# A change to a kernel

A Trainium2 kernel in raw Bass. Each change is traced through the code before it is run; then its result is given, and at the end why.

## The inputs

From the reference program:

~~~python
D_MODEL = 1024
BATCH = 1
SEQ = 512
DEPTH = 1
DEC_BATCH = 8
DEC_SEQ = 4
PAST_LEN = 1024
PAGE_SIZE = 128
GLA_HEADS = 4
GLA_DK = 64
GLA_DV = 128
GLA_GATE_RANK = 16
GLA_TAU = 16.0
GLA_CHUNK = 16
GLA_WIDTH = GLA_HEADS * GLA_DV
NSA_HEADS = 8
NSA_KV_GROUPS = 2
NSA_REP = NSA_HEADS // NSA_KV_GROUPS
NSA_DH = 64
NSA_WIDTH = NSA_HEADS * NSA_DH
KV_WIDTH = NSA_KV_GROUPS * NSA_DH
CMP_STRIDE = 16
CMP_LEN = 2 * CMP_STRIDE
SEL_BLOCK = 64
SEL_PER = SEL_BLOCK // CMP_STRIDE
SEL_TOP_N = 16
WINDOW = 512
Q_BLOCK = 64
D_FF = 2816
CONV_W = 3
RMS_EPS = 1e-6
BIG = 1e30
IN_SIZES = (GLA_HEADS * GLA_DK, GLA_HEADS * GLA_DK, GLA_WIDTH, GLA_GATE_RANK, GLA_WIDTH,
            NSA_WIDTH, KV_WIDTH, KV_WIDTH, KV_WIDTH, KV_WIDTH, KV_WIDTH, KV_WIDTH, 3 * NSA_HEADS)
D_IN = sum(IN_SIZES)
kernel_name = "hymba_gla_nsa_convffn_step"
~~~

The reference program's inputs, by name, type and shape:

~~~text
x_prompt: float32 [1, 512, 1024]
x_sample: float32 [8, 4, 1024]
cache_kv: float32 [1, 80, 128, 4, 2, 64]
cache_win: float32 [1, 8, 512, 2, 2, 64]
state_gla: float32 [1, 8, 4, 64, 128]
state_conv: float32 [1, 8, 2, 2816]
page_table: int32 [8, 8]
c_prompt: float32 [1, 1024]
c_sample: float32 [8, 1024]
norm1: float32 [1, 1024]
norm2: float32 [1, 1024]
w_ada: float32 [1, 1024, 6144]
b_ada: float32 [1, 6144]
w_in: float32 [1, 1024, 2856]
w_gla_a: float32 [1, 16, 256]
b_gla_a: float32 [1, 256]
gla_norm: float32 [1, 512]
q_norm: float32 [1, 64]
kc_norm: float32 [1, 64]
ks_norm: float32 [1, 64]
kw_norm: float32 [1, 64]
w_ck: float32 [1, 32, 64, 64]
w_cv: float32 [1, 32, 64, 64]
nsa_norm: float32 [1, 512]
w_out: float32 [1, 1024, 1024]
w_up: float32 [1, 1024, 2816]
w_gate: float32 [1, 1024, 2816]
conv_w: float32 [1, 3, 2816]
conv_b: float32 [1, 2816]
w_down: float32 [1, 2816, 1024]
~~~

## The kernel

This version passes the check below. Parts that the changes do not touch are left out, as marked.

~~~python
from contextlib import ExitStack
import numpy as np
import concourse.bass as bass
from concourse import mybir
F32 = mybir.dt.float32
I32 = mybir.dt.int32
F32R = mybir.dt.float32r
ALU = mybir.AluOpType
ACT = mybir.ActivationFunctionType
AX = mybir.AxisListType
P = 128
D = 1024
KD = D // P
SEQ = 512
NB = 8
TS = 4
NS = NB * TS
# ... lines 18 to 20 left out
TOK = SEQ + NS
HALF = TOK // 2
QT = SEQ // P
TILES = QT + 1
ROWS = [P] * QT + [NS]
# ... lines 26 to 32 left out
G = 2
R = 4
# ... lines 35 to 41 left out
DF = 2816
FT = DF // P
EPS = 1e-6
# ... lines 45 to 51 stand in the diff
ZW = Z_NG + 3 * G * R
PTW = 1664
STREAM = ([("a", n) for n in range(4)]
          + [("w", 0, 512), ("w", C_GA, 528), ("w", C_GV, 512),
# ... lines 56 to 59 left out
def projection_units():
    units = []
    for n, item in enumerate(STREAM):
        if item[0] == "a":
            continue
        c0, width = item[1], item[2]
        if c0 == 0:
            units += [("f", n, ("gqk", j), P * j, P) for j in range(4)]
        elif c0 == C_GA:
            units += [("f", n, ("ga", 0), 0, 16)] + [("f", n, ("gr", j), 16 + P * j, P) for j in range(4)]
        else:
# ... lines 71 to 82 stand in the diff
        cols[name] = (at, at + width)
        at += width
    return cols, at
CC, CW = constant_columns()
def constants():
    c = np.zeros((P, CW), np.float32)
    def put(name, a):
        a = np.asarray(a, np.float32)
        c[:a.shape[0], CC[name][0]:CC[name][0] + a.shape[1]] = a
    slope = 2.0 ** -np.arange(1, G * R + 1)
    p = np.arange(P)[:, None]
    put("ident", np.eye(P))
    gap = (SEQ - P + p) - np.arange(SEQ)[None]
    put("dist", np.where(gap >= 0, gap, 1000 * BIG))
    t = P * np.arange(QT)[None, :, None] + p[:, :, None]
    e = CST * np.arange(32)[None, None] + CMP - 1
    ok = (t >= e) & (np.arange(32) < NCP)
    put("cbias", np.where(ok[:, :, None], slope[None, None, :, None] * (t - e)[:, :, None], BIG).reshape(P, -1))
# ... lines 101 to 103 left out
    put("tri16", tri / TAU)
    b, s = np.arange(NS) // TS, np.arange(NS) % TS
    stri = (b[:, None] == b[None]) & (s[:, None] <= s[None])
    put("stri", stri)
    put("stri16", stri / TAU)
    put("pair", np.arange(P)[:, None] // 64 == np.arange(P)[None] // 64)
    row, turn_seq = np.arange(PR) % NS, np.arange(PR) // NS
    rs, rt = slope[row // TS][:, None], (row % TS)[:, None]
    put("sbias", rs * (PAST + rt - np.arange(PAST)[None]))
    col = np.arange(NS)
    its = SPT * np.arange(TURNS)[None, :, None] + turn_seq[:, None, None]
    seen = (col[None, None] // TS == its) & (col % TS <= rt[:, :, None])
    put("nbias", np.where(seen, rs[:, :, None] * (rt[:, :, None] - col % TS), BIG).reshape(PR, -1))
    d = WIN + rt - np.arange(WIN)[None]
    put("wbias", np.where(d <= WIN, rs * d, BIG))
    put("dcbias", rs * (PAST + rt - (CST * np.arange(NCS)[None] + CMP - 1)))
    g = np.arange(PR) // (R * TS)
    put("group", (g[:, None] == g[None]) & (row[:, None] % TS == row[None] % TS))
# ... lines 122 to 128 stand in the diff
    def __init__(self, eng, sem):
        self.eng, self.sem, self.base, self.n, self.i, self.per = eng, sem, 0, 0, None, 0
    def mark(self, ins):
        ins.then_inc(self.sem, 1)
        self.n += 1
    def settle(self):
        at = self.base + self.n
        self.eng.wait_ge(self.sem, at if self.i is None else self.i * self.per + at)
# ... lines 137 to 144 left out
def hybrid_layer(nc, A, out, cst):
    scr_gate = nc.dram_tensor("scr_gate", (SPT, G * R, TS, 3, TURNS), F32, kind="Internal").ap()
    with ExitStack() as ctx:
        def sb(name, shape, dt=F32):
            return ctx.enter_context(nc.sbuf_tensor(name, shape, dt))
        def sem(name):
            return ctx.enter_context(nc.semaphore(name))
        ctx.enter_context(nc.allow_non_contiguous_dma(reason="small gathers of gates and scalars"))
        twin = [ctx.enter_context(nc.psum_tensor(f"bank{n}", [P, 2, 512], F32)) for n in ("01", "23", "47", "56")]
        bank = [twin[n][:, h, :] for n, h in ((0, 0), (0, 1), (1, 0), (1, 1), (2, 0), (3, 0), (3, 1), (2, 1))]
# ... lines 155 to 165 left out
        with ExitStack() as scope:
            feat, ring, z, gr, qk, room, cs = [scope.enter_context(nc.sbuf_tensor(n, sh, F32)) for n, sh in shapes.items()]
# ... lines 168 to 185 left out
        def at(a, *shape, rows=P):
            n = 1
            for s in shape:
                n *= s
            v = room[0:rows, a:a + n]
            if len(shape) == 2:
                return v.rearrange("p (a b) -> p a b", b=shape[1])
            if len(shape) == 3:
                return v.rearrange("p (a b c) -> p a b c", b=shape[1], c=shape[2])
            return v
        def const(name, rows=P):
            return cs[0:rows, CC[name][0]:CC[name][1]]
# ... lines 198 to 204 left out
        ident, eps = const("ident"), const("eps")
        zf = z[:, :, :].rearrange("p a b -> p (a b)")
        rf = ring[:, :, :].rearrange("p a b -> p (a b)")
        cond, cexp = at(0, P, rows=SEQS * KD), at(1024, P, rows=SEQS * KD)
        frows = qk[0:20, :, :].rearrange("p a b -> p (a b)")[:, 0:DF]
        rows = at(9984, P, rows=74)
# ... lines 211 to 216 stand in the diff
        gqk = at(3328, 4, TOK)
        gaT = at(5504, TOK, rows=16)
        la, lt = at(6048, TILES, 256), at(7328, TILES, 256)
# ... lines 220 to 227 left out
        S = at(0, 2, DV)
# ... lines 229 to 244 left out
        ones = at(18432, P)
# ... lines 246 to 288 left out
        def down_tile(s, k):
            c = k // KD
            low, high = down_part(s, c)
            w = slice((k - PARTS[c][0]) * P, (k - PARTS[c][0] + 1) * P)
            return low[:, w], high[:, w]
        ld_cond, ld_rows, ld_const, ld_consts, ld_x, ld_frows, ld_small = map(
            sem, ("ld_cond", "ld_rows", "ld_const", "ld_consts", "ld_x", "ld_frows", "ld_small"))
        ld_place = [sem(f"ld_place{n}") for n in range(4)]
        cols_t, cols_ok, cexp_ok, csil_ok, cT_t, cT_ok, conv_t, conv_ok = map(
# ... lines 298 to 305 stand in the diff
        la_out, la_ok, lal_ok, lag_ok, b_out, dl_ok, ex_ok, glaq_ok = map(
            sem, ("la_out", "la_ok", "lal_ok", "lag_ok", "b_out", "dl_ok", "ex_ok", "glaq_ok"))
        dec_ok, keyc_ok, att_out, att_ok, o_out, o_ok = map(
            sem, ("dec_ok", "keyc_ok", "att_out", "att_ok", "o_out", "o_ok"))
        ld_s0, vm_ok, sg_out, sg_ok = map(sem, ("ld_s0", "vm_ok", "sg_out", "sg_ok"))
        gla_over, ld_wk, ld_wv = map(sem, ("gla_over", "ld_wk", "ld_wv"))
        st, st_y = sem("st"), sem("st_y")
        st_gla, st_gate = sem("st_gla"), sem("st_gate")
        cmp_pe, cmp_dve, cmp_act = map(sem, ("cmp_pe", "cmp_dve", "cmp_act"))
        cs_out, cs_ok, ce_ok, cp_ok, cpt_out, cpt_ok = map(
# ... lines 316 to 328 stand in the diff
        ld_d = [[sem(f"ld_d{k}{c}") for c in range(3)] for k in range(2)]
        w_high_ok, w_split, u_high_ok, u_split, d_high_ok, d_split = map(
            sem, ("w_high_ok", "w_split", "u_high_ok", "u_split", "d_high_ok", "d_split"))
        fh_ok, fl_ok, ah_ok, al_ok = map(sem, ("fh_ok", "fl_ok", "ah_ok", "al_ok"))
        y_ok, res_ok, a_ok = [[sem(f"{n}_ok{k}") for k in range(2)] for n in ("y", "res", "a")]
        y_out, yt_out = map(sem, ("y_out", "yt_out"))
        u_out, cv_ok, cvd_ok, gel_ok = map(sem, ("u_out", "cv_ok", "cvd_ok", "gel_ok"))
        ut_t, ut_ok = sem("ut_t"), sem("ut_ok")
        dve_steps, act_steps = sem("dve_steps"), sem("act_steps")
        ATT = [(r, br, t, g) for r in range(R) for br in range(2) for t in range(QT) for g in range(G)]
# ... lines 339 to 341 left out
            return (td_ok, sum(on_dve)) if on_dve[u] else (ta_ok, u + 1 - sum(on_dve))
        def pt_home(u):
            r, br, t, g = ATT[u]
            first = pt[br][g][:, t * P:(t + 1) * P]
            return bass.AP(tensor=first.tensor, offset=first.offset, ap=[first.ap[0], [384, t + 1], [1, P]])
        DONE = []
        done_a = done_u = done_s = 0
        for n, item in enumerate(STREAM):
# ... lines 350 to 356 stand in the diff
            return (fe_ok, 4 * turn + k // 2 + 1) if k % 2 else (feat_ok, 6 * turn + k // 2 + 1)
        def ada_bank(m):
            return bank[(4 if m < 4 else 2) + m % 2]
        def ada_rows(m):
            return arow[(0 if m < 4 else 2) + m % 2]
        def stream_slot(n):
            p = PLACE[n]
            return ring[:, p, :] if p < 2 else zf[:, (p - 2) * SLOT:(p - 1) * SLOT]
# ... lines 365 to 368 left out
        def unit_home(unit):
            kind, _, (name, j), _, width = unit
            if kind == "t":
                return z[0:ROWS[j], j, name:name + width]
# ... lines 373 to 394 left out
        def _(sp):
# ... lines 396 to 398 left out
            sp.dma_start(cond[KD:SEQS * KD, :], A["c_sample"].rearrange("s (k p) -> (s k) p", p=P)).then_inc(ld_cond, 16)
            sp.dma_start(cs[:, 0:FIRST], cst[:, 0:FIRST]).then_inc(ld_const, 16)
# ... lines 401 to 411 left out
            for n, item in enumerate(STREAM):
                former = [m for m in range(n) if PLACE[m] == PLACE[n]]
                if former:
                    sp.wait_ge(*DONE[former[-1]])
                c0, width = (item[1] * 512, 512) if item[0] == "a" else item[1:]
                sp.dma_start(stream_slot(n)[:, 0:KD * width].rearrange("p (k n) -> p k n", k=KD),
                             (w_ada if item[0] == "a" else w_in)[:, :, c0:c0 + width]).then_inc(loaded(n)[0], 16)
# ... lines 419 to 421 left out
                if n == 5:
# ... lines 423 to 432 left out
                    sp.dma_start(cs[:, FIRST:CW], cst[:, FIRST:CW]).then_inc(ld_consts, 16)
            sp.wait_ge(*DONE[-2])
# ... lines 435 to 466 left out
            sp.wait_ge(*DONE[-1])
            sp.wait_ge(st_gla, 32)
            for b in range(NB):
                load_keys(b)
                if b == 4:
                    sp.wait_ge(st, 16 * 12)
                    sp.wait_ge(mx_ok, KD)
                    sp.wait_ge(mgs_ok, 1)
# ... lines 475 to 531 left out
        def _(pool):
# ... lines 533 to 535 left out
            pool.wait_ge(feat_ok, 6)
# ... lines 537 to 540 left out
            for b in range(NB // 2):
                pool.tensor_scalar(vm[0][:, b, :], z[0:NS, QT, 0:H * DV], const("seqmask", NS)[:, b:b + 1], None,
                                   ALU.mult).then_inc(vm_ok, 1)
            pool.wait_ge(sg_out, 2)
            for b in range(NB // 2):
                pool.tensor_scalar(vm[1][:, b, :], z[0:NS, QT, 0:H * DV],
                                   const("seqmask", NS)[:, NB // 2 + b:NB // 2 + b + 1], None,
                                   ALU.mult).then_inc(vm_ok, 1)
            pool.wait_ge(o_ok, 2 * QT)
            pool.dma_start(out[6].rearrange("l b (p hh) d e -> (l b hh d) p e", p=2), S).then_inc(st_gla, 16)
            pool.wait_ge(gla_over, 1)
# ... lines 552 to 558 stand in the diff
                                       ALU.mult).then_inc(hb_ok, 1)
            pool.wait_ge(gate_ok, 1)
            for b in range(NB):
# ... lines 562 to 597 left out
        def _(pe):
# ... lines 599 to 604 left out
            flip(bank[1][:, 0:KD * SEQS], cexp, KD * SEQS).then_inc(cT_t, 1)
            def norm_columns(turn, first, last):
                for k in range(first, last):
                    if k == 5 or k == 6:
                        pe.wait_ge(mod_ok, k - 2)
# ... lines 610 to 620 left out
            def ada_group(m):
                n = STREAM.index(("a", m))
                pe.wait_ge(*loaded(n))
                w = stream_slot(n)[:, 0:KD * 512].rearrange("p (k n) -> p k n", k=KD)
                if m == 4:
                    pe.wait_ge(unit_act, EARLY // 2)
                    pe.wait_ge(unit_dve, EARLY // 2)
                if m >= 2:
                    pe.wait_ge(mod_ok, m - 1)
                for k in range(KD):
                    band = slice((k % 4) * BAND, (k % 4 + 1) * BAND)
                    last = pe.matmul(ada_bank(m)[band, :], cT[:, k, :], w[:, k, :],
                                     start=(k < 4), stop=(k >= 4), skip_group_check=True)
                last.then_inc(ada_out, 1)
            def ada_flip(m):
# ... lines 636 to 642 stand in the diff
                pe.wait_ge(*loaded(n))
                item = STREAM[n]
                w = stream_slot(n)[:, 0:KD * item[2]].rearrange("p (k n) -> p k n", k=KD)
# ... lines 646 to 652 stand in the diff
                                         w[:, k, 0:width], start=(k == 0), stop=(k == KD - 1))
                else:
                    for k in range(KD):
# ... lines 656 to 670 stand in the diff
            ada_flip(0)
            norm_transposes(0)
            for m in (2, 3):
# ... lines 674 to 679 left out
            for u in range(EARLY):
                unit_product(u)
                if u == 2:
                    pe.wait_ge(ld_frows, 48)
# ... lines 684 to 689 stand in the diff
            pe.wait_ge(ld_small, 80)
            pe.wait_ge(samp_ok, 2)
            pe.wait_ge(ld_consts, 16)
            for t in range(TILES):
                dst = bank[4 + t // 2][0:ROWS[t], (t % 2) * 256:(t % 2 + 1) * 256]
                pe.matmul(dst, gaT[:, t * P:t * P + ROWS[t]], wga[:, :], start=True, stop=False)
                last = pe.matmul(dst, const("tri", 1)[:, 0:ROWS[t]], bga[:, :], start=False, stop=True)
# ... lines 697 to 702 stand in the diff
                for t in range(QT):
                    pe.matmul(bank[4 + p][:, t * P:(t + 1) * P], la[:, t, p * P:(p + 1) * P], const("tri16"),
                              start=True, stop=True)
                last = pe.matmul(bank[6][:, p * NS:(p + 1) * NS], la[0:NS, QT, p * P:(p + 1) * P],
                                 const("stri16", NS), start=True, stop=True)
            last.then_inc(b_out, 1)
# ... lines 709 to 714 stand in the diff
                t, p, u = step // 2, step % 2, step % 2
                pe.wait_ge(keyc_ok, step + 1)
                for hh in range(2):
                    part = slice(hh * DK, (hh + 1) * DK)
                    for c in range(NCH):
                        pe.matmul(bank[4 + hh][:, c * CH:(c + 1) * CH], keyc[u][part, c, :],
                                  qe[part, p, t * P + c * CH:t * P + (c + 1) * CH], start=True, stop=True)
# ... lines 722 to 729 stand in the diff
                pe.wait_ge(att_ok, step + 1)
                if step >= 1:
                    pe.wait_ge(o_ok, step)
                for hh in range(2):
                    part, head = slice(hh * DK, (hh + 1) * DK), 2 * p + hh
                    v = z[:, t, head * DV:(head + 1) * DV]
                    dst = bank[6 + hh][:, 0:P]
                    pe.matmul(dst, att[:, u, hh, :], v, start=True, stop=(t == 0))
                    if t:
                        pe.matmul(dst, qg[part, p, t * P:(t + 1) * P], S[part, p, :], start=False, stop=True)
                for hh in range(2):
                    part, head = slice(hh * DK, (hh + 1) * DK), 2 * p + hh
# ... lines 742 to 744 left out
            for h in range(H):
                p, part = h // 2, slice((h % 2) * DK, (h % 2 + 1) * DK)
# ... lines 747 to 755 left out
            for h in range(H):
# ... lines 757 to 759 left out
                for b in range(NB):
                    last = pe.matmul(bank[4 + h % 2][:, p * NS + b * TS:p * NS + (b + 1) * TS], s0[part, b, p, :],
                                     qg[part, p, SEQ + b * TS:SEQ + (b + 1) * TS],
                                     start=False, stop=(b == NB - 1), skip_group_check=True)
# ... lines 764 to 770 left out
            for half in range(2):
                pe.wait_ge(vm_ok, NB // 2 * (half + 1))
                if half:
                    pe.wait_ge(sg_ok, 4)
                for h in range(H):
                    p, part = h // 2, slice((h % 2) * DK, (h % 2 + 1) * DK)
# ... lines 777 to 782 stand in the diff
            ada_flip(11)
            pe.wait_ge(gla_over, 1)
            pe.wait_ge(unit_act, 15)
            pe.wait_ge(unit_dve, 14)
# ... lines 787 to 795 left out
            for j, c in enumerate((Z_KC, Z_VC, Z_KS, Z_KW)):
# ... lines 797 to 805 left out
            pe.wait_ge(mod_ok, 12)
# ... lines 807 to 813 left out
            def fold(dst, raw):
# ... lines 815 to 823 left out
            for n, (kv, b) in enumerate(((1, 6), (0, 4))):
                pe.wait_ge(cmp_dve, n + 1)
                fold(lambda part: bank[b][part, 0:NCP], lambda g, h: praw[:, kv, g, h:h + NCP]).then_inc(cmp_pe, 1)
# ... lines 827 to 829 left out
            pe.matmul(bank[6][:, 0:NCP], const("pair"), ksq[:, 0:NCP], start=True, stop=True).then_inc(cmp_pe, 1)
# ... lines 831 to 870 left out
            def block_values(r):
                if r >= 2:
                    pe.wait_ge(osq_ok, r - 1)
# ... lines 874 to 876 left out
            def values(r, br):
# ... lines 878 to 881 left out
                for k in range(QT):
                    for g in range(G):
                        last = pe.matmul(bank[6 + r % 2][g * DH:(g + 1) * DH, k * P:SEQ],
                                         z[:, k, v0 + g * DH:v0 + (g + 1) * DH],
                                         pt[br][g][:, k * 384 + k * P:k * 384 + SEQ],
                                         start=False, stop=(br == 1 and k == QT - 1), skip_group_check=True)
                last.then_inc(pv_out, 1)
            scores(0)
            scores(1)
            for n in range(NU // 2):
# ... lines 892 to 894 left out
                if n % 8 == 0:
                    block_values(n // 8)
# ... lines 897 to 903 stand in the diff
            for r in range(R):
                last = pe.matmul(bank[4][:, :], ones, osq[r], start=(r == 0), stop=(r == R - 1))
            last.then_inc(ss_out, 1)
            pe.wait_ge(ov_ok, R)
            pe.wait_ge(s_ok, NU)
            for k, n in enumerate((2, 3, 5, 6)):
                for t in range(QT):
                    last = flip(bank[n][:, t * P:(t + 1) * P], z[:, t, k * P:(k + 1) * P])
                last.then_inc(mg_t, 1)
# ... lines 913 to 919 stand in the diff
                if w == 0:
                    pe.wait_ge(ld_k[slot][0], 64 * (q // 2 + 1))
                elif w == 3:
# ... lines 923 to 925 left out
                elif p >= PIECES + 2:
# ... lines 927 to 931 left out
            def band(s):
                return slice(s * NS, (s + 1) * NS)
            def sample_turn(u, following):
# ... lines 935 to 944 left out
                else:
                    pe.wait_ge(mx_ok, H)
                    pe.wait_ge(orr_ok, 1)
                    pe.wait_ge(mgs_ok, 1)
# ... lines 949 to 978 left out
                pe.matmul(bank[4][0:PR, 128:128 + NCS], const("group", PR), pc, start=True, stop=True).then_inc(da_pe, 1)
# ... lines 980 to 1023 left out
            pe.wait_ge(mxq_ok, 1)
# ... lines 1025 to 1098 left out
        def _(act_eng):
# ... lines 1100 to 1112 left out
            def norm(turn):
                first = 3 * KD * turn
                a.wait_ge(feat_ok, 6 * turn + 1)
                for k in range(1, KD, 2):
                    a.wait_ge(xn_t, 9 * turn + k + 1 + (k > 4))
                    a.activation(feat[:, k, 0:SEQ], norm_bank(k)[:, :], ACT.Identity, bias=mod[:, first + k, 0:1],
# ... lines 1119 to 1121 left out
            norm_roots(0)
            norm(0)
            def unit_out_of_bank(n):
# ... lines 1125 to 1132 stand in the diff
                steps.link(a.activation(v, la[0:rows_, tiles, :], ACT.Abs))
# ... lines 1134 to 1139 stand in the diff
                                   (ebl, bT[:, :, P - 1:SEQ:P], 1.0), (efac, efac, 1.0),
                                   (ebs, tail[:, :, TS - 1::TS], 1.0)):
                last = a.activation(dst, src, ACT.Exp, scale=sign)
            last.then_inc(ex_ok, 1)
            a.wait_ge(glaq_ok, 1)
            def decays(step):
                t, p, u = step // 2, step % 2, step % 2
                if step >= 2:
                    a.wait_ge(keyc_ok, step - 1)
# ... lines 1149 to 1155 left out
            unit_out_of_bank(EARLY + 2)
            for step in range(2 * QT):
                if step + 2 < 2 * QT:
# ... lines 1159 to 1164 stand in the diff
            a.wait_ge(unit_dve, 14)
            for t in range(TILES):
                m = ROWS[t]
# ... lines 1168 to 1170 left out
                for j, c in enumerate((Z_KS, Z_KW)):
# ... lines 1172 to 1177 left out
            for r in range(R):
                a.wait_ge(q_t, r + 1)
                a.activation(qT[:, r, 0:SEQ], bank[4 + r][:, :], ACT.Copy, scale=qgain[:, 0:1]).then_inc(qT_ok, 1)
# ... lines 1181 to 1207 left out
            def transposed(n):
                for u in (2 * n, 2 * n + 1):
# ... lines 1210 to 1213 left out
                    if u >= 16 and (u % 8) < 4:
                        a.wait_ge(pv_out, u // 8 - 1)
                    a.activation(pt_home(u), bank[4 + u % 2][:, 0:(t + 1) * P].rearrange("p (k c) -> p k c", c=P),
                                 ACT.Copy).then_inc(ta_ok, 1)
            def out_squares(r):
                a.wait_ge(ov_ok, r + 1)
                a.activation(osq[r], bank[6 + r % 2][:, :], ACT.Square).then_inc(osq_ok, 1)
# ... lines 1221 to 1228 left out
            a.wait_ge(ss_out, 1)
            root(orr, bank[4][:, :], 1.0 / (G * R * DH)).then_inc(orr_ok, 1)
            def rounded_features(turn, first, last):
                for k in range(first, min(last, KD)):
                    a.wait_ge(*(normed(1, k) if turn else (mx_ok, k + 1)))
                    a.activation(rounded(qk[:, k, 0:SEQ]), feat[:, k, 0:SEQ], ACT.Copy).then_inc(fh_ok, 1)
                if last > KD:
                    a.wait_ge(*((feat_ok, 12) if turn else (mx_ok, KD + 2)))
                    a.activation(rounded(qk[:, :, SEQ:TOK]), feat[:, :, SEQ:TOK], ACT.Copy).then_inc(fh_ok, 1)
            def piece(p):
                a.wait_ge(dt_out, p + 1)
                a.activation(piece_home(p), bank[piece_bank(p)][:, :], ACT.Copy).then_inc(dt_act, 1)
            def sample_turn(u, following):
# ... lines 1242 to 1255 left out
                a.activation(dpt[:, 0:8, :].rearrange("p (a k) n -> p a (k n)", a=2), wide[:, :, :], ACT.Copy).then_inc(da_act, 1)
                pieces(22, PIECES)
            a.wait_ge(pv_out, 2 * R)
# ... lines 1259 to 1269 left out
            for n in range(KD):
                a.wait_ge(ld_w[n % 2], 48 * (n // 2 + 1))
                behind(a, y_out, n - 1)
                a.activation(rounded(w_high[n % 2]), w_raw[n % 2], ACT.Copy).then_inc(w_high_ok, 1)
            def rounded_up(n):
                for j in range(2):
                    a.wait_ge(ld_u[n % 2][j], 16 * (n // 2 + 1))
                    a.activation(rounded(u_high[n % 2][j]), u_low[n % 2][j], ACT.Copy).then_inc(u_high_ok, 1)
# ... lines 1278 to 1299 left out
            def rounded_act(n):
                a.wait_ge(a_ok[n % 2], n // 2 + 1)
                a.activation(rounded(act_high(n)), act[:, n, :], ACT.Copy).then_inc(ah_ok, 1)
            def rounded_down(n):
                for c in range(3):
                    low, high = down_part(n % 2, c)
                    a.wait_ge(ld_d[n % 2][c], 16 * (n // 2 + 1))
                    a.activation(rounded(high), low, ACT.Copy).then_inc(d_high_ok, 1)
# ... lines 1308 to 1318 left out
        def _(v):
# ... lines 1320 to 1334 left out
            v.tensor_copy(cT[:, :, 0:SEQS],
                          bank[1][:, 0:KD * SEQS].rearrange("p (s k) -> p k s", k=KD)).then_inc(cT_ok, 1)
# ... lines 1337 to 1341 left out
            def norm(turn):
                first = 3 * KD * turn
                v.wait_ge(mod_ok, 4 if turn == 0 else 12)
# ... lines 1345 to 1347 left out
                for k in range(0, KD, 2):
                    v.wait_ge(xn_t, 9 * turn + k + 1 + (k > 4))
                    v.tensor_scalar(feat[:, k, 0:SEQ], norm_bank(k)[:, :], gain[:, k, 0:1], mod[:, first + k, 0:1],
                                    ALU.mult, ALU.add).then_inc(feat_ok, 1)
                v.wait_ge(xn_t, 9 * turn + 6)
                src = bank[6][:, 0:KD * NS].rearrange("p (k b t) -> p k b t", k=KD, t=TS)
                dst = per_seq(feat[:, :, SEQ:TOK])
                v.tensor_tensor(dst, src, spread(gain[:, :, 1:SEQS], TS), ALU.mult).then_inc(feat_ok, 1)
                v.wait_ge(feat_ok, 6 * turn + 5)
                v.tensor_tensor(dst, dst, spread(mod[:, first:first + KD, 1:SEQS], TS), ALU.add).then_inc(feat_ok, 1)
            def ada_row_out(m):
                v.wait_ge(ada_out, m + 1)
                v.tensor_copy(ada_rows(m), ada_bank(m)[:, :]).then_inc(ada_row, 1)
            def mod_group(m):
                v.wait_ge(ada_t, m + 1)
                v.tensor_tensor(mod[:, 4 * m:4 * m + 4, :],
                                ada_bank(m)[:, 0:4 * SEQS].rearrange("p (e c) -> p e c", c=SEQS),
                                spread(cols[:, 16 + 4 * m:20 + 4 * m], SEQS), ALU.add).then_inc(mod_ok, 1)
            def unit_out_of_bank(n):
                home = unit_home(UNITS[n])
                v.wait_ge(unit_out, n + 1)
                v.tensor_copy(home, unit_bank(n)[0:home.shape[0], 0:home.shape[-1]]).then_inc(unit_dve, 1)
# ... lines 1370 to 1376 left out
            for n in range(1, EARLY, 2):
                unit_out_of_bank(n)
# ... lines 1379 to 1385 stand in the diff
                if n == 9:
                    v.wait_ge(samp_out, 2)
                    v.tensor_copy(gaT[:, SEQ:TOK], bank[6][0:16, 0:NS])
                    v.tensor_copy(gr[:, :, SEQ:TOK],
                                  bank[6][:, NS:5 * NS].rearrange("p (j n) -> p j n", j=4)).then_inc(samp_ok, 1)
# ... lines 1391 to 1396 left out
            for j, (m, tiles) in enumerate(((P, slice(0, QT)), (NS, slice(QT, TILES)))):
# ... lines 1398 to 1427 left out
            def chunk_keys(step):
                t, p, u = step // 2, step % 2, step % 2
                v.wait_ge(dec_ok, step + 1)
# ... lines 1431 to 1437 left out
            for step in range(2 * QT):
                t, p, u = step // 2, step % 2, step % 2
                v.wait_ge(att_out, step + 1)
# ... lines 1441 to 1445 left out
                v.wait_ge(o_out, step + 1)
# ... lines 1447 to 1492 left out
            for t in range(TILES):
                m = ROWS[t]
                src = z[0:m, t, Z_Q:Z_KC].rearrange("p (g r d) -> p g r d", g=G, r=R)
                dst = qn[0:m, t, :].rearrange("p (r g d) -> p g r d", g=G, r=R)
                rs = sq[0:m, t, 0:8].rearrange("p (g r) -> p g r", g=G)
                v.tensor_tensor(dst, src, spread(rs, DH), ALU.mult).then_inc(qn_ok, 1)
# ... lines 1499 to 1559 left out
            def block_weights(t):
# ... lines 1561 to 1575 left out
                steps.mark(v.tensor_tensor(s, s, among(const("cmask")[:, t * 32:(t + 1) * 32], G * R), ALU.mult))
# ... lines 1577 to 1585 left out
                              bank[4 + t % 2][:, 0:2 * P].rearrange("p (g n) -> p g n", g=2)).then_inc(cpt_ok, 1)
            def biased(n):
                for u in (2 * n, 2 * n + 1):
# ... lines 1589 to 1595 stand in the diff
                                           ALU.add, ALU.min, smn[:, u % 8:u % 8 + 1]).then_inc(s_ok, 1)
            def gated(n):
                r, br, t, _ = ATT[2 * n]
# ... lines 1599 to 1606 left out
            def transposed(n):
                for u in (2 * n, 2 * n + 1):
# ... lines 1609 to 1612 left out
                    if u >= 16:
                        v.wait_ge(pv_out, u // 8 - 1)
                    v.tensor_copy(pt_home(u), bank[4 + u % 2][:, 0:(t + 1) * P].rearrange("p (k c) -> p k c", c=P)).then_inc(td_ok, 1)
            def out_columns(r):
                v.wait_ge(pv_out, 2 * r + 2)
                v.tensor_scalar(feat[:, H + r, 0:SEQ], bank[6 + r % 2][:, :], cols[:, 70 + r:71 + r], None,
                                ALU.mult).then_inc(ov_ok, 1)
# ... lines 1620 to 1628 left out
            for k, n in enumerate((2, 3, 5, 6)):
                v.wait_ge(mg_t, k + 1)
                v.tensor_tensor(feat[:, k, 0:SEQ], bank[n][:, :], gr[:, k, 0:SEQ], ALU.mult).then_inc(mx_ok, 1)
            v.wait_ge(orr_ok, 1)
# ... lines 1633 to 1639 stand in the diff
            link(v.memset(qbd, 0.0))
            v.wait_ge(ld_g, 16)
            def queries(u):
                for g in range(G):
                    part = slice(g * DH, (g + 1) * DH)
# ... lines 1645 to 1651 left out
            def raw_output(u):
                for g in range(G):
                    part, first = slice(g * DH, (g + 1) * DH), SEQ + u * SPT * TS
                    src = bank[u][part, 0:P].rearrange("p (s g r t) -> p s g r t", s=SPT, g=G, r=R)[:, :, g, :, :]
                    last = v.tensor_copy(feat[part, H:KD, first:first + SPT * TS].rearrange("p r (s t) -> p s r t", s=SPT), src)
                return last
            def sample_turn(u, following):
# ... lines 1659 to 1661 left out
                v.tensor_tensor(dwin[:, 0:WIN], bank[7][0:PR, :], const("wbias", PR), ALU.add).then_inc(da_dve, 1)
# ... lines 1663 to 1712 left out
                mine = gdec[:, :, u:u + 1]
# ... lines 1714 to 1741 left out
            v.tensor_tensor(sqs, feat[:, H:KD, SEQ:TOK], feat[:, H:KD, SEQ:TOK], ALU.mult).then_inc(mxq_ok, 1)
            link(v.tensor_tensor(feat[:, H:KD, SEQ:TOK], feat[:, H:KD, SEQ:TOK], spread(cols[:, 66 + H:66 + KD], NS), ALU.mult))
            v.wait_ge(mx_act, TILES + 3)
            v.tensor_tensor(feat[:, H:KD, SEQ:TOK], feat[:, H:KD, SEQ:TOK], among(ors, R), ALU.mult).then_inc(mx_ok, 2)
            def residual(first):
                gate = (2 + 3 * first) * KD
                for n in range(KD):
# ... lines 1749 to 1753 left out
                    v.tensor_tensor(per_seq(yT[:, s, SEQ:TOK]), per_seq(span[s][:, SEQ:TOK]),
                                    spread(m[:, 1:SEQS], TS), ALU.mult).then_inc(y_ok[s], 1)
# ... lines 1756 to 1821 left out
~~~

## The check

Each version is built for the chip and then run in the instruction-level simulator with its race detector on. The run must end, and the outputs must be finite and agree with the reference within bounds. A version can fail by a data race, a semaphore race, a deadlock, NaN or inf, wrong values, a read of memory that it has not written, or a refusal by the build. The simulator fills memory that was never written with NaN and refuses most reads of bytes that still belong to an earlier tile.

## Change 1, to the kernel above

~~~diff
--- before.py
+++ after.py
@@ -45,7 +45,7 @@
 BIG = 1e30
 SEQS = 1 + NB
 BAND = 32
-FIRST = P + 1 + SEQS
+FIRST = P + 1 + BAND
 TAU = 16.0
 C_GQ, C_GV, C_GA, C_GR, C_NQ, C_KC, C_END = 0, 512, 1024, 1040, 1552, 2064, 2856
 Z_GV, Z_Q, Z_KC, Z_VC, Z_KS, Z_VS, Z_KW, Z_VW, Z_NG = 0, 512, 1024, 1152, 1280, 1408, 1536, 1664, 1792
@@ -71,12 +71,12 @@
             z = 0 if c0 == C_GV else Z_Q + c0 - C_NQ
             units += [("t", n, (z, t), 0, width) for t in range(TILES)]
     return units
-LATE = 144
+LATE = 176
 UNITS = projection_units()
 EARLY = 14
 def constant_columns():
     at, cols = 0, {}
-    for name, width in (("ident", P), ("eps", 1), ("fold", SEQS), ("dist", SEQ), ("cbias", QT * G * R * 32), ("cmask", QT * 32),
+    for name, width in (("ident", P), ("eps", 1), ("fold", BAND), ("dist", SEQ), ("cbias", QT * G * R * 32), ("cmask", QT * 32),
                         ("tri", P), ("tri16", P), ("stri", NS), ("stri16", NS), ("pair", P),
                         ("sbias", PAST), ("nbias", TURNS * NS), ("wbias", WIN), ("dcbias", NCS + 1),
                         ("group", PR), ("seqmask", NB), ("block", NSEL), ("slope", G * R)):
@@ -122,7 +122,7 @@
     put("seqmask", b[:, None] == np.arange(NB)[None])
     put("block", np.tile(np.arange(NSEL), (P, 1)))
     put("slope", np.tile(slope, (P, 1)))
-    put("fold", p % 32 == np.arange(SEQS)[None])
+    put("fold", p % BAND == np.arange(BAND)[None])
     put("eps", np.full((P, 1), EPS))
     return c
 class Steps:
@@ -211,6 +211,7 @@
         xn, junk = at(4864, TILES, D), at(10112, D)
         kgain = at(13856, 2, DH)
         silu = at(3584, H, TOK)
+        srow = [at(14000 + 512 * n, 512) for n in range(2)]
         arow = [at(n, 512) for n in (1408, 256, 1408, 18608)]
         qn = at(14000, TILES, G * R * DH)
         sqj = at(2560, 768)
@@ -298,8 +299,8 @@
             sem, ("cols_t", "cols_ok", "cexp_ok", "csil_ok", "cT_t", "cT_ok", "conv_t", "conv_ok"))
         ada_out, ada_row, ada_t, mod_ok = map(sem, ("ada_out", "ada_row", "ada_t", "mod_ok"))
         rstd_ok, xn_ok, xn_t, feat_ok, fe_ok, ld_x0 = map(sem, ("rstd_ok", "xn_ok", "xn_t", "feat_ok", "fe_ok", "ld_x0"))
-        unit_out, unit_act, unit_dve, samp_out, samp_ok = map(
-            sem, ("unit_out", "unit_act", "unit_dve", "samp_out", "samp_ok"))
+        unit_out, unit_act, unit_dve, samp_out, samp_ok, sr_out, sr_ok = map(
+            sem, ("unit_out", "unit_act", "unit_dve", "samp_out", "samp_ok", "sr_out", "sr_ok"))
         qsq_ok, qss_ok, qrs_ok, qn_ok, q_t, qT_ok, k_t, kT_ok, kv_ok = map(
             sem, ("qsq_ok", "qss_ok", "qrs_ok", "qn_ok", "q_t", "qT_ok", "k_t", "kT_ok", "kv_ok"))
         gexp_ok, gate_ok = map(sem, ("gexp_ok", "gate_ok"))
@@ -316,13 +317,13 @@
             sem, ("cs_out", "cs_ok", "ce_ok", "cp_ok", "cpt_out", "cpt_ok"))
         hb_free, hb_ok, s_out, s_ok, e_ok, f_ok, t_out, ta_ok, td_ok = map(
             sem, ("hb_free", "hb_ok", "s_out", "s_ok", "e_ok", "f_ok", "t_out", "ta_ok", "td_ok"))
-        pv_out, op_out, osq_ok, ov_ok, ss_out, orr_ok, mg_t, ones_ok = map(
-            sem, ("pv_out", "op_out", "osq_ok", "ov_ok", "ss_out", "orr_ok", "mg_t", "ones_ok"))
+        pv_out, op_out, osq_ok, ov_ok, ss_out, orr_ok, mg_t = map(
+            sem, ("pv_out", "op_out", "osq_ok", "ov_ok", "ss_out", "orr_ok", "mg_t"))
         ld_k = [[sem(f"ld_k{n}{h}") for h in range(2)] for n in range(2)]
         ld_v, v_free, dt_out, dt_act, dt_dve, dq_ok = map(sem, ("ld_v", "v_free", "dt_out", "dt_act", "dt_dve", "dq_ok"))
         da_pe, da_dve, da_act = map(sem, ("da_pe", "da_dve", "da_act"))
         ld_g, mx_act, mx_t, mx_ok = map(sem, ("ld_g", "mx_act", "mx_t", "mx_ok"))
-        mgs_t, mgs_ok, mxq_ok = map(sem, ("mgs_t", "mgs_ok", "mxq_ok"))
+        mgs_ok, mxq_ok = map(sem, ("mgs_ok", "mxq_ok"))
         gs_ok, init_ok = sem("gs_ok"), sem("init_ok")
         ld_w = [sem(f"ld_w{k}") for k in range(2)]
         ld_u = [[sem(f"ld_u{k}{j}") for j in range(2)] for k in range(2)]
@@ -350,7 +351,9 @@
             mine = [u for u in UNITS if u[1] == n]
             done_a, done_u = done_a + (item[0] == "a"), done_u + len(mine)
             done_s += bool(mine) and mine[0][0] == "f"
-            DONE.append((ada_out, done_a) if not mine else (samp_out, done_s) if mine[0][0] == "f" else (unit_out, done_u))
+            DONE.append((ada_out, done_a) if not mine else (sr_out, done_s) if mine[0][0] == "f" else (unit_out, done_u - 1))
+        ROWED = [n for n, item in enumerate(STREAM) if item[0] == "w"]
+        ROW_BANK = [4, 5, 4, 3, 3, 3]
         def norm_bank(k):
             return bank[(0, 1, 2, 3, 7, 4, 5, 0)[k]]
         def normed(turn, k):
@@ -552,7 +555,7 @@
             pool.dma_start(out[7].rearrange("l b (p hh) d e -> (l hh d) b p e", p=2), s0).then_inc(st_gla, 16)
             pool.wait_ge(hb_free, 1)
             pool.wait_ge(st_gla, 32)
-            pool.memset(ones, 1.0).then_inc(ones_ok, 1)
+            pool.memset(ones, 1.0).then_inc(hb_ok, 1)
             for r in range(R):
                 for g in range(G):
                     pool.tensor_scalar(hb[:, 2 * r + g, :], const("dist"), const("slope")[:, g * R + r:g * R + r + 1], None,
@@ -636,7 +639,7 @@
                 pe.wait_ge(ada_row, m + 1)
                 for e in range(4):
                     last = pe.matmul(ada_bank(m)[:, e * SEQS:(e + 1) * SEQS], ada_rows(m)[:, e * P:(e + 1) * P],
-                                     const("fold"), start=True, stop=True)
+                                     const("fold")[:, 0:SEQS], start=True, stop=True)
                 last.then_inc(ada_t, 1)
             def unit_product(u):
                 kind, n, dst, c0, width = UNITS[u]
@@ -646,7 +649,11 @@
                 if u >= 4:
                     pe.wait_ge(unit_act if u % 2 == 0 else unit_dve, (u - 4) // 2 + 1 if u < EARLY else u // 2)
                 b = unit_bank(u)
-                if kind == "t":
+                if kind == "t" and dst[1] == QT:
+                    r = ROWED.index(n)
+                    pe.wait_ge(sr_ok, r + 1)
+                    last = pe.matmul(b[0:NS, 0:width], const("fold"), srow[r % 2][:, 0:width], start=True, stop=True)
+                elif kind == "t":
                     t = dst[1]
                     for k in range(KD):
                         last = pe.matmul(b[0:ROWS[t], 0:width], feat[:, k, t * P:t * P + ROWS[t]],
@@ -656,15 +663,25 @@
                         last = pe.matmul(b[0:width, :], w[:, k, c0:c0 + width], feat[:, k, 0:SEQ],
                                          start=(k == 0), stop=(k == KD - 1))
                 last.then_inc(unit_out, 1)
-                if kind == "f" and UNITS[u + 1][1] != n:
-                    pe.wait_ge(conv_ok, 1)
-                    pe.wait_ge(feat_ok, 6)
-                    for j, (_, _, _, c0, width) in enumerate([m for m in UNITS if m[1] == n]):
-                        for k in range(KD):
-                            last = pe.matmul((bank[7] if item[1] == 0 else bank[6])[0:width, j * NS:(j + 1) * NS],
-                                             w[:, k, c0:c0 + width], feat[:, k, SEQ:TOK],
-                                             start=(k == 0), stop=(k == KD - 1))
-                    last.then_inc(samp_out, 1)
+            def sample_rows(r):
+                n = ROWED[r]
+                item = STREAM[n]
+                w = stream_slot(n)[:, 0:KD * item[2]].rearrange("p (k n) -> p k n", k=KD)
+                c0 = 16 if item[1] == C_GA else 0
+                if c0:
+                    for k in range(KD):
+                        pe.matmul(bank[6][0:16, 0:NS], w[:, k, 0:16], feat[:, k, SEQ:TOK], start=(k == 0), stop=(k == KD - 1))
+                for k in range(KD):
+                    band = slice((k % 4) * BAND, (k % 4 + 1) * BAND)
+                    last = pe.matmul(bank[ROW_BANK[r]][band, 0:item[2] - c0], feat[:, k, SEQ:TOK], w[:, k, c0:item[2]],
+                                     start=(k < 4), stop=(k >= 4), skip_group_check=True)
+                last.then_inc(sr_out, 1)
+            def sample_columns(r):
+                pe.wait_ge(sr_ok, r + 1)
+                for j in range(4):
+                    dst = bank[7][:, j * NS:(j + 1) * NS] if r == 0 else bank[6][:, (j + 1) * NS:(j + 2) * NS]
+                    last = pe.matmul(dst, srow[r % 2][:, j * P:(j + 1) * P], const("fold"), start=True, stop=True)
+                last.then_inc(samp_out, 1)
             pe.wait_ge(cT_ok, 1)
             ada_group(0)
             ada_group(1)
@@ -684,6 +701,19 @@
                     for f in range(FT):
                         last = flip(bank[7][:, f * 20:(f + 1) * 20], frows[:, f * P:(f + 1) * P], 20)
                     last.then_inc(conv_t, 1)
+                if u == 3:
+                    pe.wait_ge(feat_ok, 6)
+                    pe.wait_ge(mod_ok, 4)
+                    sample_rows(0)
+                if u == 4:
+                    pe.wait_ge(conv_ok, 1)
+                    sample_columns(0)
+                if u == 6:
+                    sample_rows(1)
+                if u == 8:
+                    sample_columns(1)
+                if u == 10:
+                    sample_rows(2)
             pe.wait_ge(unit_act, EARLY // 2)
             pe.wait_ge(unit_dve, EARLY // 2)
             pe.wait_ge(mod_ok, 4)
@@ -697,6 +727,7 @@
             last.then_inc(la_out, 1)
             unit_product(EARLY)
             unit_product(EARLY + 1)
+            sample_rows(3)
             ada_group(4)
             pe.wait_ge(lag_ok, 2)
             for p in range(2):
@@ -709,6 +740,7 @@
             unit_product(EARLY + 2)
             unit_product(EARLY + 3)
             ada_flip(4)
+            pe.wait_ge(sr_ok, 4)
             ada_group(5)
             pe.wait_ge(glaq_ok, 1)
             for step in range(2 * QT):
@@ -722,8 +754,13 @@
                 flip(bank[4][:, 2 * P:3 * P], keyc[u][:, NCH - 1, :]).then_inc(att_out, 1)
                 if step in (1, 3):
                     ada_flip(5 + step // 2)
+                    if step == 3:
+                        pe.wait_ge(sr_ok, 5)
                     ada_group(6 + step // 2)
                 unit_product(EARLY + 4 + step)
+                if step in (2, 7):
+                    pe.wait_ge(mod_ok, 6 if step == 2 else 8)
+                    sample_rows(4 if step == 2 else 5)
                 if step == 5:
                     ada_flip(7)
                     ada_group(8)
@@ -777,6 +814,7 @@
                     last = pe.matmul(bank[4 + 2 * half + p][part, :], kdsT[:, p, part],
                                      vm[half][:, :, h * DV:(h + 1) * DV], start=True, stop=True)
                 last.then_inc(sg_out, 1)
+            pe.wait_ge(sr_ok, 6)
             for m in range(9, 12):
                 ada_flip(m - 1)
                 ada_group(m)
@@ -897,7 +935,7 @@
                 if n % 4 == 1 and n >= 4:
                     values((n // 4 - 1) // 2, (n // 4 - 1) % 2)
             values(R - 1, 1)
-            pe.wait_ge(ones_ok, 1)
+            pe.wait_ge(hb_ok, 1)
             pe.wait_ge(osq_ok, R)
             pe.wait_ge(ta_ok, NU - NU // 4)
             pe.wait_ge(td_ok, NU // 4)
@@ -913,7 +951,7 @@
             pe.wait_ge(mx_ok, 2)
             for k in range(H):
                 last = flip(bank[7][:, k * NS:(k + 1) * NS], z[0:NS, QT, k * P:(k + 1) * P], NS)
-            last.then_inc(mgs_t, 1)
+            last.then_inc(mg_t, 1)
             def piece(p):
                 q, w, b = p // 7, p % 7, piece_bank(p)
                 slot, h = q % 2, w // 3
@@ -1125,8 +1163,14 @@
                 home = unit_home(UNITS[n])
                 a.wait_ge(unit_out, n + 1)
                 a.activation(home, unit_bank(n)[0:home.shape[0], 0:home.shape[-1]], ACT.Copy).then_inc(unit_act, 1)
+            def sample_rows_out(r):
+                n = STREAM[ROWED[r]][2] - (16 if r == 1 else 0)
+                a.wait_ge(sr_out, r + 1)
+                a.activation(srow[r % 2][:, 0:n], bank[ROW_BANK[r]][:, 0:n], ACT.Copy).then_inc(sr_ok, 1)
             for n in range(0, EARLY, 2):
                 unit_out_of_bank(n)
+                if n in (2, 6, 10):
+                    sample_rows_out(n // 4)
             a.wait_ge(la_ok, 2)
             for rows_, tiles in ((P, slice(0, QT)), (NS, slice(QT, TILES))):
                 v = lt[0:rows_, tiles, :]
@@ -1134,6 +1178,7 @@
                 steps.link(a.activation(v, v, ACT.Exp, scale=-1.0))
                 a.activation(v, v, ACT.Ln, bias=1.0).then_inc(lal_ok, 1)
             unit_out_of_bank(EARLY)
+            sample_rows_out(3)
             a.wait_ge(dl_ok, 1)
             tail = bT[:, :, SEQ:TOK]
             for dst, src, sign in ((qe, qe, 1.0), (qg, bT, 1.0), (kes, tail, -1.0), (kds, kds, 1.0),
@@ -1159,6 +1204,9 @@
                     decays(step + 2)
                 if step % 2 == 0:
                     unit_out_of_bank(EARLY + 4 + step)
+                if step == 2:
+                    sample_rows_out(4)
+            sample_rows_out(5)
             unit_out_of_bank(EARLY + 12)
             unit_out_of_bank(EARLY + 14)
             a.wait_ge(unit_act, 15)
@@ -1379,7 +1427,7 @@
                 if n == 1:
                     v.wait_ge(conv_t, 1)
                     v.tensor_copy(conv[:, :, :], bank[7][:, 0:FT * 20].rearrange("p (f c) -> p f c", c=20)).then_inc(conv_ok, 1)
-                if n == 3:
+                if n == 5:
                     v.wait_ge(samp_out, 1)
                     v.tensor_copy(gqk[:, :, SEQ:TOK],
                                   bank[7][:, 0:4 * NS].rearrange("p (j n) -> p j n", j=4)).then_inc(samp_ok, 1)
@@ -1589,7 +1637,7 @@
                     r, br, t, g = ATT[u]
                     w = (t + 1) * P
                     v.wait_ge(s_out, u + 1)
-                    v.wait_ge(hb_ok, 2 * r + g + 1)
+                    v.wait_ge(hb_ok, 2 * r + g + 2)
                     if u >= 8:
                         v.wait_ge(t_out, u - 7)
                     v.tensor_tensor_reduce(sc[u % 8][:, 0:w], bank[u % 4][:, 0:w], hb[:, 2 * r + g, SEQ - w:SEQ], 1.0, 3e38,
@@ -1633,7 +1681,7 @@
             v.wait_ge(ov_ok, R)
             for r in range(R):
                 v.tensor_tensor(feat[:, H + r, 0:SEQ], feat[:, H + r, 0:SEQ], orr, ALU.mult).then_inc(mx_ok, 1)
-            v.wait_ge(mgs_t, 1)
+            v.wait_ge(mg_t, 5)
             v.tensor_tensor(feat[:, 0:H, SEQ:TOK], bank[7][:, 0:H * NS].rearrange("p (k n) -> p k n", k=H),
                             gr[:, :, SEQ:TOK], ALU.mult).then_inc(mgs_ok, 1)
             v.wait_ge(st, 16 * 12)
~~~

### Trace

1. Hunks in order.
   - FIRST and "fold" go from SEQS=9 to BAND=32 columns; LATE 144→176; fold becomes `p % BAND == np.arange(BAND)`.
   - `srow`: two 512-column buffers at room 14000 and 14512.
   - `sr_out`, `sr_ok` are added; `ones_ok`, `mgs_t` go. DONE for "f" items becomes `(sr_out, done_s)`, for "t" items `(unit_out, done_u - 1)`. ROWED and ROW_BANK=[4,5,4,3,3,3] are new.
   - The ones memset increments hb_ok; biased waits move by one.
   - ada_flip slices fold to 9 columns.
   - PE: the QT unit becomes a fold of srow; sample_rows and sample_columns replace the tail of "f" units and are placed at u=3,4,6,8,10, after unit 15, and at steps 2 and 7; sr_ok waits precede ada groups 5, 7, 9.
   - ACT: sample_rows_out. DVE: the samp_out 1 copy moves from n=3 to n=5.
   - mgs_t becomes the fifth mg_t.

2. Constants. FIRST = 128+1+32 = 161 = end of fold, so the first DMA still covers ident, eps, fold. `const("fold")[:, 0:SEQS]` holds the old values. LATE's use is left out; 176 exceeds 161 as 144 exceeded 138.

3. Arithmetic. sample_rows computes `feat[:, k, SEQ:TOK]` (128×32 stationary) times w into band k%4, 32 partitions of a bank. k=0..3 start, k=4..7 accumulate. The Trainium skill's PSUM page states that `first_mm` clears only the quadrants written, so the four bands of one bank do not disturb each other. Folding 128 rows by p%32 adds k and k+4 for all four bands. In sample_columns, srow as lhsT gives [128,32]; in the QT unit, fold as lhsT gives [32,width]. For r=1, c0=16 leaves 512 columns, and ga goes separately to bank 6. Shapes agree.

4. Unit numbers. w0 gives units 0..3; C_GA gives one ga plus four gr, units 4..8; C_GV gives 9..13; the next items give 14..18, 19..23, 24..28.

5. Early banks. Can bank 4 at u=3 still be in use? It served ada group 2 and norm_bank(5). `pe.wait_ge(mod_ok, 4)` covers the ada use. The norm read by ACT also produces feat[:,5], which units 0..3 already consume; the wait for it lies in left-out lines. Bank 5 (rows 1) is covered by feat_ok 6 and mod_ok 4. Bank 6's norm read is closed by feat_ok 6. Bank 7 at sample_columns(0) follows `pe.wait_ge(conv_ok, 1)`. Bank 4 again at u=10 follows sr_ok 1, already waited for at u=4.

6. Early handshake. ACT copies units 0 and 2, then waits for sr_out 1, given after unit 3. PE unit 4 waits unit_act 1; columns(0) then wait sr_ok 1. ACT at n=6 waits sr_out 2, given after unit 6; columns(1) at u=8 wait sr_ok 2. ACT at n=10 waits sr_out 3; unit 13 waits sr_ok 3. DVE at n=5 waits samp_out 1 from u=4, and at n=9 samp_out 2 from u=8. No cycle.

7. srow reuse. rows_out(2) overwrites srow[0] after sr_out 3, issued after columns(0) on PE; the TensorE page gives matmuls in-order completion. rows_out(3) follows columns(1); rows_out(4) follows unit 13; rows_out(5) follows unit 18 at step 0. Each rewrite is ordered. Whether other room tenants touch 14000..15024 before qn is in left-out lines.

8. Late bank 3. rows(3) follow the full early unit waits; ada_group(5) in bank 3 waits sr_ok 4. flip(5) at step 1 reuses bank 3; rows(4) at step 2 wait mod_ok 6. ada_group(7) at step 3 waits sr_ok 5. flip(7) at step 5; rows(5) at step 7 wait mod_ok 8. ada_group(9) waits sr_ok 6. Could mod_ok 6 deadlock at step 2? flip(5) is already issued at step 1; the place of DVE's mod_group(5) is left out, so no cycle is shown.

9. Renamed counts. hb_ok: memset gives 1, tensor number 2r+g gives 2r+g+2; PE's wait for 1 is the memset, first on the same engine. mg_t: four output flips, then the sample flip as fifth; the earlier waits k+1 stay. Both hold.

10. Stream slots for "t" items. GV: units 9..12 read w, rows(2) come at u=10, DONE is unit_out 13, that is unit 12. The QT unit reads srow only. For 14..18, rows come after 15 and DONE is 18. For 19..23, rows at step 2 follow unit 20 and DONE is 23, unit 22. For 24..28, rows follow unit 25 and DONE is 28, unit 27. All reads precede DONE.

11. Stream slots for "f" items. w0: units 0..3, then rows(0) at u=3: sr_out 1 comes last. C_GA: DONE is (sr_out, 2). `if u == 6: sample_rows(1)` gives it after unit 6, yet `unit_product(7)` and `unit_product(8)` still read `w[:, k, c0:c0 + width]` at columns 272..400 and 400..528 of that slot. Does another line hold the loader? `sp.wait_ge(*DONE[former[-1]])` is the printed guard. The old samp_out came after unit 8. Unit 7 also stands behind unit_dve, so the loader can act first.

12. Does a later item take that slot? PLACE is left out. Places 2 and 3 lie in z, which unit 9's copy begins to write, so all items from GV on need places 0 and 1. If C_GA sits in the ring, the next load there overwrites columns that units 7 and 8 read, unordered unless an earlier wait of SP covers them. If C_GA sits in z, the DVE and ACT copies wait unit_out 10 or more, past unit 8, and nothing breaks.

13. Weighing. Handshakes, banks and counts close on the printed lines; step 11 is the one release that comes before its last readers. It is a race if the C_GA slot is refilled before SP has passed a wait that covers units 7 and 8, which two ring places serving twelve later items make plausible but not shown. The forecast is a data race between the stream DMA and units 7 and 8, with real doubt from the unseen PLACE.

Verdict before the run: it fails with a data race (chance of passing: 44 in 100).

### Result

The version failed with a data race.

~~~text
RaceCondition: Single-core race (core 0)
WRITE(ring) without proper synchronization with prior op READ(ring) which is PE instruction #197, but this WRITE is only synchronized with PE instructions through #196. The current op is SDMA packets on HWDGE queue of SP (qSPDynamicHW) engines 0,1,2,3,4,5,6,7,8,9,10,11,12,13,14,15 (#29 on engine 0).
Prior Instruction I-2750 :  PE Matmult wait:S[unit_dve]>=2 out=[dt.float32@bank23_set+512:[[1024, 128], [1, 512]]] in=[dt.float32@feat_set:[[4352, 128], [1, 512]], dt.float32@ring_set+4496:[[8448, 128], [1, 128]]] start_tensor_calc=True stop_tensor_calc=False tile_size=(128, 128) tile_position=(0, 0) 
Current Instruction I-88 :  SP DMACopy wait:S[sr_out]>=2 out=[dt.float32@ring_set+4224:[[8448, 128], [512, 8], [1, 512]]] in=[dt.float32@in_w_in_dram_set+1552:[[2856, 128], [365568, 8], [1, 512]]] queue=qSPDynamicHW mode=Copy oob_is_err=True cce_op=AluOpType.bypass single_packet=False ant_dge_precooked=True  update:S[ld_place1]+=16
Prior Instruction Traceback:
  File
~~~

## Trying a fix

Step 11's early release: I-88 loads columns from 1552 (C_NQ) into `ring` place 1 on sr_out 2, while PE #197, unit 7 (unit_dve 2, 4496 - 4224 = 272), still reads C_GA there. Only the C_GA release must follow unit 8; `unit_out` 9 does.

~~~diff
--- before.py
+++ after.py
@@ -352,5 +352,6 @@
             done_a, done_u = done_a + (item[0] == "a"), done_u + len(mine)
             done_s += bool(mine) and mine[0][0] == "f"
-            DONE.append((ada_out, done_a) if not mine else (sr_out, done_s) if mine[0][0] == "f" else (unit_out, done_u - 1))
+            DONE.append((ada_out, done_a) if not mine else (sr_out, done_s) if item[1] == 0
+                        else (unit_out, done_u - (mine[0][0] == "t")))
         ROWED = [n for n, item in enumerate(STREAM) if item[0] == "w"]
         ROW_BANK = [4, 5, 4, 3, 3, 3]
~~~

The C_GA release becomes unit_out 9, after unit 8 and after sample_rows(1), which PE issues before unit 7. w0 keeps sr_out 1, and the other items keep their counts. PE reaches unit 8 without the refill, since units 7 and 8 need only earlier copies, so no cycle appears. The doubt is a hidden second race: srow shares room columns with qn and perhaps with left-out tenants. Chance of passing: 72 in 100.

The patched version passed the check.

The run confirms that the C_GA release at unit_out 9 clears the reported race, and no second race showed, so the forecast's doubt over srow was not borne out; the patched version was not run on a chip. The patch cures the fault and keeps every part of the change except the release count of the C_GA item. It gives up only the overlap of the C_NQ load with units 7 and 8, which was the race itself.

## Why change 1 failed

The rule, from the code and the message, is that a slot may be refilled only after its last reader. Before the change, samp_out for the C_GA item came after unit 8, under `UNITS[u + 1][1] != n`, and that protected these reads. A chip would be exposed too: the Trainium skill's overview says engines synchronize only through semaphores and calls unsynced access a real hazard. Neither version was run on a chip, so wrong data was not observed.

The trace in hindsight. The forecast was right. Step 11 decided it. Step 12 rested on the left-out PLACE table, and its inference that later items need places 0 and 1 was a guess from z being written. The message settles the open doubt of steps 12 and 13: C_GA sits in place 1, and the C_NQ load refills it. The left-out lines noted in steps 5, 7 and 8 concern other memory and waits; the patched version has the same code there, and it passed the simulator check.

To carry over. When a change moves or replaces the increment that releases a streamed buffer slot, list every instruction, on any engine, that still uses the slot, and check that the wait before the refill covers all of them.
